# A change to a kernel

A Trainium2 kernel in raw Bass. Each change is traced through the code before it is run; then its result is given, and at the end why.

## The inputs

From the reference program:

~~~python
D_MODEL = 1024
BATCH = 1
SEQ = 1024
DEPTH = 1
D_MIX = 2 * D_MODEL
D_SSM = D_MIX // 2
SSM_HEAD_DIM = 64
SSM_HEADS = D_SSM // SSM_HEAD_DIM
SSM_GROUPS = 2
SSM_HEADS_PER_GROUP = SSM_HEADS // SSM_GROUPS
D_STATE = 128
D_CONV = 5
CHUNK = 128
D_XBC = D_SSM + 2 * SSM_GROUPS * D_STATE
D_ATTN = D_MIX - D_SSM
ATTN_HEADS = 8
ATTN_HEAD_DIM = D_ATTN // ATTN_HEADS // 2
ATTN_V_DIM = 2 * ATTN_HEAD_DIM
Q_BLOCK = 128
D_IN_PROJ = D_SSM + D_XBC + 2 * SSM_HEADS + 4 * D_ATTN
ALPHA = (2.0 * DEPTH) ** 0.25
BETA = (8.0 * DEPTH) ** -0.25
LN_EPS = 1e-5
RMS_EPS = 1e-5
_first_inputs = first_inputs
_narrow_inputs = first_inputs
CHUNK_2 = 64
D_MIX_2 = D_MODEL
HEAD_DIM = 64
GROUP_W = D_MIX_2 // 4
A_GROUPS = GROUP_W // HEAD_DIM
A_BLOCK = 128
B_HEADS = GROUP_W // HEAD_DIM
B_PREV_CHUNKS = 8
B_BAND = (B_PREV_CHUNKS + 1) * CHUNK_2
REL_CLIP = 128
C_HEADS = GROUP_W // HEAD_DIM
IDX_HEADS = 8
IDX_DIM = 64
TOPK_MAX = 256
T5_BUCKETS = 32
T5_MAX_DIST = 128
N_MEM = 256
def setup_inputs(seed=0):
    out = dict(first_inputs(seed))
    for name, value in second_inputs(seed + 1).items():
        if name != "x":
            out[name + "_2"] = value
    for name, value in third_inputs(seed + 2).items():
        if name != "x":
            out[name + "_3"] = value
    return out
def setup_inputs(seed=0):
    import zlib
    import numpy as np
    out = dict(_drawn_inputs(seed))
    spreads = {}
    factors = {'sinks_3': 2.82, 'norm_mlp_g_3': 2.714}
    for name, (base, spread) in spreads.items():
        noise = np.random.default_rng([zlib.crc32(name.encode()), seed]).standard_normal(out[name].shape)
        drawn = base * np.exp(spread * noise) if base else spread * noise
        out[name] = __import__('jax').numpy.asarray(drawn.astype(out[name].dtype))
    for name, factor in factors.items():
        out[name] = (out[name] * factor).astype(out[name].dtype)
    return out
~~~

## The kernel

This version passes the check below. Parts that the changes do not touch are left out, as marked.

~~~python
import math
from contextlib import ExitStack
import concourse.bass as bass
from concourse import mybir
P = 128
D = 1024
S = 1024
ST = S // P
KT = D // P
F32 = mybir.dt.float32
F32R = mybir.dt.float32r
ALU = mybir.AluOpType
# ... lines 13 to 16 left out
HD = 64
# ... lines 18 to 84 left out
class Transfers:
    def __init__(self, S, name, lanes, order=()):
        self.sems, self.values, self.n = [S[f"{name}{i}"] for i in range(lanes)], [0] * lanes, 0
        self.order = list(order)
        self.at = {x: (self.sems[i % lanes], 16 * (i // lanes + 1)) for i, x in enumerate(self.order)}
# ... lines 90 to 135 left out
    for half in range(2):
# ... lines 137 to 179 left out
    sp, S, L, dr, m = K.sp, K.S, K.loads, K.dr, K.p1
# ... lines 181 to 207 left out
def split_hi(K, item):
    a, S, m = K.a, K.S, K.p1
    a.wait_ge(*K.loads[("nat", item)])
    if item >= 4:
        a.wait_ge(S["nat_mm"], ST * (item // 2 - 1))
    a.activation(m.whi[item % 4], m.stage[item % 2], ACT.Copy).then_inc(S["nw_hi"], 1)
def split_lo(K, item):
    v, S, m = K.v, K.S, K.p1
    v.wait_ge(S["nw_hi"], item + 1)
    v.tensor_tensor(m.wlo[item % 4], m.stage[item % 2], m.whi[item % 4], ALU.subtract).then_inc(S["nw_lo"], 1)
def dve_norm(K):
    v, S, m = K.v, K.S, K.p1
# ... lines 220 to 225 left out
    def turned_lo(st):
        v.wait_ge(S["ln_hi"], st + 1)
        cols = slice(st * P, (st + 1) * P)
        v.tensor_tensor(K.hTlo[:, :, cols], by_k(K.pair[3]), K.hThi[:, :, cols], ALU.subtract).then_inc(S["ln_lo"], 1)
# ... lines 230 to 264 left out
    a, S, m = K.a, K.S, K.p1
# ... lines 266 to 288 left out
    pe, S, m = K.pe, K.S, K.p1
# ... lines 290 to 315 left out
def pool_norm(K):
    g, S, m = K.g, K.S, K.p1
    g.wait_ge(S["half"], 1)
    def saved(n):
        w, half = NAT[n // ST]
# ... lines 321 to 324 left out
    for st in range(ST):
        g.wait_ge(S["ln_var"], st + 1)
        s = K.stat[st][:, 14:15]
        g.tensor_tensor(s, s, K.half, ALU.pow).then_inc(S["ln_rstd"], 1)
# ... lines 329 to 343 left out
    for name, _, _ in ROW_KINDS:
# ... lines 345 to 354 left out
def act_item(K, n):
    if n >= len(ITEM0):
        return
    K.a.wait_ge(*K.loads[("item", n)])
# ... lines 359 to 363 left out
def dve_item(K, n):
# ... lines 365 to 367 left out
    K.v.tensor_tensor(K.it_lo[n % 2], K.it_stage[n % 2], K.it_hi[n % 2], ALU.subtract).then_inc(K.S["it_lo"], 1)
def item_quarter(K, n, pair, q):
    half, ks = q // 2, range(4 * (q % 2), 4 * (q % 2) + 4)
    ss = slice(half * 512, (half + 1) * 512)
# ... lines 372 to 379 left out
    sp, S, L, dr, m = K.sp, K.S, K.loads, K.dr, K.p2
# ... lines 381 to 397 left out
def pe_conv(K):
    pe, S, m = K.pe, K.S, K.p2
    def item(n):
# ... lines 401 to 442 left out
def act_conv(K):
    a, S, m = K.a, K.S, K.p2
# ... lines 445 to 453 left out
    for r in range(14):
# ... lines 455 to 467 left out
        if 0 <= silu < 12:
# ... lines 469 to 473 left out
            a.activation(to, m.acc[silu % 3], ACT.Silu, bias=K.convb[:, tile:tile + 1]).then_inc(S["conv_silu"], 1)
# ... lines 475 to 482 left out
        if r == 2:
# ... lines 484 to 486 left out
            a.activation(u, u, ACT.Exp, scale=-1.0).then_inc(S["dt_u"], 1)
# ... lines 488 to 495 left out
def dve_conv(K):
    v, S, vs, m = K.v, K.S, K.vs, K.p2
# ... lines 498 to 531 left out
    for r in range(12):
        tile = CONV_TILES[r]
        if r == 8:
# ... lines 535 to 537 left out
            v.tensor_tensor(K.to_end, K.bank[7][:, 0:256].rearrange("p (s n) -> p s n", s=ST), K.cum, ALU.subtract).then_inc(S["cum_sub"], 1)
# ... lines 539 to 568 left out
    g, S, m = K.g, K.S, K.p2
# ... lines 570 to 597 left out
    pe, S = K.pe, K.S
# ... lines 599 to 609 left out
def act_quarters(K, ks):
    a, S, qk = K.a, K.S, K.p3.qk
    for k in ks:
        x = k // 2
        if k % 2:
# ... lines 615 to 617 left out
            a.activation(qk[x % 3][0], K.bank[x % 2], ACT.Copy, scale=HD ** -0.5 if k // 4 % 2 == 0 else 1.0).then_inc(S["qk_hi"], 1)
        if k % 4 == 3:
            act_item(K, QK_ITEM + k // 4 + 2)
def dve_quarters(K, ks):
    v, S = K.v, K.S
    for k in ks:
        x = k // 2
        if k % 2:
# ... lines 626 to 628 left out
            hi, lo = K.p3.qk[x % 3]
            if k // 4 % 2 == 0:
                v.scalar_tensor_tensor(lo, K.bank[x % 2], HD ** -0.5, hi, ALU.mult, ALU.subtract).then_inc(S["qk_lo"], 1)
            else:
                v.tensor_tensor(lo, K.bank[x % 2], hi, ALU.subtract).then_inc(S["qk_lo"], 1)
# ... lines 634 to 636 left out
    sp, S, L, m = K.sp, K.S, K.loads, K.p3
# ... lines 638 to 661 left out
        for part in range(2):
# ... lines 663 to 684 left out
def pe_turned(K, c):
    pe, S, m = K.pe, K.S, K.p3
    pe.wait_ge(S["sc_misc"], K.misc_order.index(("turn", c)))
# ... lines 688 to 691 left out
def pe_scan(K):
    pe, S, m = K.pe, K.S, K.p3
# ... lines 694 to 707 left out
    def gathered(use, ch, scaled):
# ... lines 709 to 712 left out
        pe.wait_ge(S["sc_scaled"], scaled)
# ... lines 714 to 731 left out
        for half in range(2):
# ... lines 733 to 779 left out
    a, S, m = K.a, K.S, K.p3
# ... lines 781 to 784 left out
        for part, (table, mask) in enumerate(((K.dtA_hi, K.upper), (K.dtA_lo, K.upper), (K.dtA_hi, K.lower))):
# ... lines 786 to 834 left out
def pool_scan(K):
    g, S, m = K.g, K.S, K.p3
# ... lines 837 to 839 left out
    def scaled(r):
# ... lines 841 to 846 left out
        g.tensor_tensor(by_head(m.scaled), by_head(m.xs[r % 2]), per_head(K.dt_end, ch, d), ALU.mult).then_inc(S["sc_scaled"], 1)
    def weights(c, gr):
# ... lines 849 to 851 left out
        else:
            g.wait_ge(S["sc_misc"], K.misc_order.index(("cb", c)) + 1)
# ... lines 854 to 873 left out
    for c in range(ST + 1):
        if c < ST - 1:
            scaled(ST + c)
        if c:
            s = K.stat[c - 1][:, 2:4]
            g.wait_ge(S["sc_ms"], c)
            g.tensor_tensor(s, s, K.half.to_broadcast([P, 2]), ALU.pow).then_inc(S["sc_rms"], 1)
# ... lines 881 to 884 left out
        for done in range(c - 1, c) if 0 < c < ST - 1 else range(ST - 2, ST) if c == ST else ():
            g.wait_ge(S["sc_misc"], K.misc_order.index(("turn", done)) + 1)
            K.stores.start(g, ("y", done), K.yT_dram[0:KT, :, done * P:(done + 1) * P].rearrange("k p s -> p k s"), m.outT if done < ST - 1 else m.E)
def lambda_dots(K):
    v, S, lq = K.v, K.S, K.p4.lq
# ... lines 890 to 899 left out
def dve_scan(K):
    v, S, vs, m = K.v, K.S, K.vs, K.p3
# ... lines 902 to 910 left out
    def faded(use, ch, d):
        v.wait_ge(S["sc_m"], K.misc_order.index(use) + 1)
# ... lines 913 to 938 left out
        half = slice(gr * 512, (gr + 1) * 512)
# ... lines 940 to 957 left out
    v.tensor_tensor(K.dtA_lo, K.dtA, K.dtA_hi, ALU.subtract).then_inc(S["dtA_lo"], 1)
    for b in range(ST):
        ch = ST - 1 - b
        dve_quarters(K, QK_PLAN[b][0])
        if b:
# ... lines 963 to 966 left out
            v.wait_ge(S["sc_misc"], K.misc_order.index(("boff", b)) + 1)
# ... lines 968 to 981 left out
    for c in range(ST + 1):
# ... lines 983 to 988 left out
        if 0 < c < ST:
# ... lines 990 to 992 left out
            else:
                v.wait_ge(S["sc_m"], K.misc_order.index(("turn", c - 2)) + 1)
            v.tensor_tensor(by_head(m.y[c % 2]), by_head(K.pair[3]), per_head(K.from_start, c, 0), ALU.mult).then_inc(S["sc_misc"], 1)
        if c < ST:
# ... lines 997 to 999 left out
            if c:
                v.wait_ge(S["sc_misc"], K.misc_order.index(("off", c)) + 1)
# ... lines 1002 to 1017 left out
    S = K.S
# ... lines 1019 to 1022 left out
    for part in range(2):
# ... lines 1024 to 1026 left out
    sp, S, L, dr, m = K.sp, K.S, K.loads, K.dr, K.p4
# ... lines 1028 to 1045 left out
        for part in range(2):
# ... lines 1047 to 1049 left out
    for half in range(2):
# ... lines 1051 to 1061 left out
    pe, S, m = K.pe, K.S, K.p4
# ... lines 1063 to 1109 left out
def act_att(K):
    a, S, m = K.a, K.S, K.p4
    for r in range(UNITS + 5):
# ... lines 1113 to 1127 left out
        if r < UNITS:
            s = K.stat[r % 12]
            for i, mp in enumerate((m.map0[r % 3], m.map1[r % 2])):
                a.wait_ge(S["att_shift"], 2 * r + i + 1)
                a.activation(mp, mp, ACT.Exp, bias=s[:, i:i + 1], scale=-1.0, accum_out=s[:, 2 + i:3 + i]).then_inc(S["att_exp"], 1)
# ... lines 1133 to 1139 left out
    v, S, vs, m = K.v, K.S, K.vs, K.p4
# ... lines 1141 to 1187 left out
def pool_att(K):
    g, S, m = K.g, K.S, K.p4
    for u in range(UNITS + 1):
        if u < UNITS:
            s = K.stat[u % 12][:, 8:9]
            g.wait_ge(S["att_ms"], u + 1)
            g.tensor_tensor(s, s, K.half, ALU.pow).then_inc(S["att_root"], 1)
# ... lines 1195 to 1202 left out
    S = K.S
    e.wait_ge(S["att_y"], UNITS)
    e.wait_ge(S["att_yc"], UNITS)
    for half in range(14, 16):
# ... lines 1207 to 1209 left out
    sp, S, L, m = K.sp, K.S, K.loads, K.p5
# ... lines 1211 to 1222 left out
    a, S, m = K.a, K.S, K.p5
# ... lines 1224 to 1243 left out
def dve_group(K, g):
    v, S, m = K.v, K.S, K.p5
# ... lines 1246 to 1258 left out
    v.tensor_tensor(m.ylo[g % 2], m.ystage[g % 2], m.yhi[g % 2], ALU.subtract).then_inc(S["og_lo"], 1)
def sp_out1(K):
    sp, S, L, m = K.sp, K.S, K.loads, K.p5
# ... lines 1262 to 1279 left out
    pe, S, m = K.pe, K.S, K.p5
# ... lines 1281 to 1299 left out
    for n, kind in TAIL1:
# ... lines 1301 to 1317 left out
def act_out1(K):
    a, S, m = K.a, K.S, K.p5
# ... lines 1320 to 1324 left out
    for n, kind in TAIL1:
        if kind == "half":
            if n == 0:
                a.wait_ge(*K.loads["bcol"])
# ... lines 1329 to 1339 left out
def pool_out1(K):
    g, S, m = K.g, K.S, K.p5
    att_over(K, g)
    for st in range(ST):
        for i in range(2):
            g.wait_ge(S[("pj_var", "pj_var2")[i]], st + 1)
            s = K.stat[(2 * st + i) % 12][:, 14:15]
            g.tensor_tensor(s, s, K.half, ALU.pow).then_inc(S[("pj_std", "pj_std2")[i]], 1)
        g.wait_ge(S["pj_h2"], st + 1)
        K.stores.start(g, ("b1p", st), K.b2in_dram[st * P:(st + 1) * P, :], m.h2[st % 4])
def dve_out1(K):
    v, S, vs, m = K.v, K.S, K.vs, K.p5
# ... lines 1352 to 1393 left out
    v.wait_ge(*K.loads["bcol"])
    vs.mark(v.tensor_scalar(K.bcol8, K.bcol, HD ** -0.5, None, ALU.mult))
    v.wait_ge(vs.sem, vs.n)
    def low(st):
        cols = slice(st * P, (st + 1) * P)
        v.wait_ge(S["pj_hT"], st + 1)
        v.tensor_tensor(K.h2lo[:, :, cols], by_k(turn_pair(K, st)), K.h2hi[:, :, cols], ALU.subtract).then_inc(S["pj_hlo"], 1)
# ... lines 1401 to 1430 left out
EARLY_K = 6
# ... lines 1432 to 1436 left out
def act_part_y(K, q, out):
    a, S, o = K.a, K.S, K.project["b2p"]
    src, hi, _ = part_y(K, q, out)
# ... lines 1440 to 1448 left out
    a.activation(hi, src, ACT.Copy).then_inc(S["py_hi"], 1)
def dve_part_y(K, q, out):
    v, S = K.v, K.S
    src, hi, lo = part_y(K, q, out)
    v.wait_ge(*S.at("py_hi", 2 * q + out + 1))
    v.tensor_tensor(lo, src, hi, ALU.subtract).then_inc(S["py_lo"], 1)
def act_part_w(K, c):
    a, S, o = K.a, K.S, K.project["b2p"]
    ks = slice(K_ORDER[2 * c], K_ORDER[2 * c] + 2)
    for half in range(2):
# ... lines 1459 to 1461 left out
def dve_part_w(K, c):
    v, S, o = K.v, K.S, K.project["b2p"]
    ks = slice(K_ORDER[2 * c], K_ORDER[2 * c] + 2)
    for half in range(2):
        v.wait_ge(*S.at("pw_hi", 2 * c + half + 1))
        v.tensor_tensor(o.wlo[half][:, ks], o.w[half][:, ks], o.whi[half][:, ks], ALU.subtract).then_inc(S["pw_lo"], 1)
# ... lines 1468 to 1476 left out
    sp, S, L, o = K.sp, K.S, K.loads, K.project[p]
# ... lines 1478 to 1489 left out
def pe_project(K, p):
    pe, S, o = K.pe, K.S, K.project[p]
    for r in range(ST + 2):
# ... lines 1493 to 1500 left out
        if r < ST:
# ... lines 1502 to 1506 left out
            for c in range(KT // 2):
# ... lines 1508 to 1511 left out
                for half in range(2):
                    for j in (2 * c, 2 * c + 1):
                        hi = o.yhi[q % 2][:, j, cols]
                        lo = o.out_lo[:, j - EARLY_K, r * P:(r + 1) * P] if out else o.ylo[q][:, j, cols]
# ... lines 1516 to 1519 left out
def dve_project(K, p):
    v, S, vs, o = K.v, K.S, K.vs, K.project[p]
# ... lines 1522 to 1524 left out
    for r in range(ST + 1):
# ... lines 1526 to 1554 left out
        if r < ST:
# ... lines 1556 to 1562 left out
            if o.bias is not None:
                if r == 0:
                    v.wait_ge(*K.loads[(p, "bias")])
# ... lines 1566 to 1568 left out
    a, S, o = K.a, K.S, K.project[p]
# ... lines 1570 to 1588 left out
    g, S, o = K.g, K.S, K.project[p]
# ... lines 1590 to 1609 left out
    sp, S, L, dr, m = K.sp, K.S, K.loads, K.dr, K.p1
# ... lines 1611 to 1616 left out
    pe, S = K.pe, K.S
# ... lines 1618 to 1625 left out
def act_rows(K, i):
    a, S = K.a, K.S
    name, n, x, w, _ = row_pieces(K)[i]
# ... lines 1629 to 1631 left out
    sp, S, L = K.sp, K.S, K.loads
# ... lines 1633 to 1635 left out
    for name, _, _ in ROW_KINDS:
# ... lines 1637 to 1641 left out
    sp, S, L, m = K.sp, K.S, K.loads, K.p2
# ... lines 1643 to 1645 left out
    pe, S, m = K.pe, K.S, K.p2
# ... lines 1647 to 1661 left out
    a, S, m = K.a, K.S, K.p2
# ... lines 1663 to 1668 left out
def dve_memory(K):
    v, S, m = K.v, K.S, K.p2
    v.wait_ge(S["mem_hi"], 1)
    v.tensor_tensor(m.mk[1], K.bank[6], m.mk[0], ALU.subtract).then_inc(S["mem_lo"], 1)
def sp_memory_out(K):
    sp, S, L, m = K.sp, K.S, K.loads, K.p2
    sp.wait_ge(S["mem_lo"], 1)
    sp.wait_ge(S["mem_out"], 3)
    for part in range(2):
# ... lines 1678 to 1680 left out
    for part in range(2):
        e.wait_ge(*K.loads[("mk_out", part)])
    e.wait_ge(*K.loads["mv_out"])
ITEMS2 = [("ik", 0)] + [("iq", i) for i in range(4)] + [(k, i) for k in ("v", "u", "z", "bg", "mg", "dg", "bq", "bk", "bv", "mq", "dq", "dk", "dv") for i in range(2)]
COLS2 = {"u": 0, "v": 256, "z": 512, "bq": 768, "bk": 1024, "bv": 1280, "bg": 1536, "dq": 1792, "dk": 2048, "dv": 2304, "dg": 2560,
         "iq": 2816, "ik": 3328, "mq": 3400, "mg": 3656}
FIRST2 = 5
PARTED = ("ik", "iq", "bq", "bk", "mq", "dq", "dk")
# ... lines 1689 to 1696 stand in the diff
    return HD + IDX_HEADS if ITEMS2[n][0] == "ik" else P
def plan_two():
    quarters = [("q", x, part) for x in range(2 * FIRST2, len(HALVES2)) for part in range(2)]
    scores = [("s", n) for n in range(len(IDX_UNITS))]
    plan = [("iw",)]
    turns = {ITEM_AT[(k, i)]: (k, i) for k in ("v", "bv", "dv") for i in range(2)}
    due = []
    for c, q in enumerate(quarters):
# ... lines 1705 to 1712 left out
        n, half = HALVES2[q[1]]
        if q[2] and half and n in turns:
            due.append((c + 1, ("t",) + turns[n]))
        if q[2] and half and ITEMS2[n] == ("bg", 0):
            due += [(c, ("mix", 0)), (c + 2, ("mix", 1))]
    return plan + [event for _, event in due]
PLAN2 = plan_two()
MISC2 = [e for e in PLAN2 if e[0] in ("iw", "t", "mix")]
def stage_uses():
    return [(n, part) for n, (kind, _) in enumerate(ITEMS2) for part in range(1 if kind in "vuz" else 2 if kind in PARTED or kind in ("bv", "dv") else 1)]
USES2 = stage_uses()
RING2, SPARE2 = 6, 4
FIRST_USES = sum(n < FIRST2 for n, _ in USES2)
# ... lines 1726 to 1729 left out
def stage_free(K, e, n, part):
    j = USES2.index((n, part))
    if j < FIRST_USES:
        return
    m, was = USES2[j - (FIRST_USES if j < FIRST_USES + RING2 else RING2)]
    kind, i = ITEMS2[m]
    if kind in ("ik", "iq"):
        for to in range(2):
            e.wait_ge(*K.stores[("stack", m, was, to)])
    elif kind in ("u", "z"):
        e.wait_ge(K.S["sg_used"], 2 * i + (1 if kind == "u" else 2))
    elif kind == "v" or (kind in ("bv", "dv") and was == 0):
        e.wait_ge(K.S["p1_turned"], MISC2.index(("t", kind, i)) + 1)
    else:
        e.wait_ge(*K.stores[("pass", m, was)])
def row2(K, n, part, exact):
    return (K.t2.ring_r if exact else K.t2.ring)[stage_at(n, part)]
def weights2(K, n):
    m = K.t2
    return (m.hi_x[n - 2], m.lo_x[n - 2]) if 2 <= n < FIRST2 else (m.hi[n % 2], m.lo[n % 2])
def items_done(K, e, n):
    e.wait_ge(K.S["p1_mm"], HALF_AT[(n, 1)] + 1)
def sp_item2(K, n):
    if n >= len(ITEMS2):
        return
    kind, i = ITEMS2[n]
    m = rows_of(n)
    if n:
        K.sp.wait_ge(K.S["w2_lo"], n)
    K.loads.start(K.sp, ("item2", n), K.t2.stage[:, :, 0:m], columns(K.w2, COLS2[kind] + i * P, m))
def act_item2(K, n):
    a, m = K.a, rows_of(n)
    if n >= len(ITEMS2):
        return
# ... lines 1764 to 1772 stand in the diff
    if n >= len(ITEMS2):
# ... lines 1774 to 1791 stand in the diff
    n, half = HALVES2[x]
    if x in (FIRST2, FIRST2 + 1):
        return {FIRST2: 6, FIRST2 + 1: 5}[x]
    return n + 2 if n >= FIRST2 and half else None
def next_items():
    at, out = 0, {}
    for x in range(len(HALVES2)):
        n = following_item(x)
        if x == FIRST2 + 1:
            out[x] = [5, 6]
        elif x != FIRST2 and n is not None and n < len(ITEMS2):
            out[x] = [n]
    return out
SPLIT_AFTER = next_items()
def pe_half_quarter(K, x, part):
    pe, S, m = K.pe, K.S, K.t2
    n, half = HALVES2[x]
    hi, lo = weights2(K, n)
    w = rows_of(n)
    ss = slice(half * 512, (half + 1) * 512)
    if part == 0:
        if x < FIRST2 or (n >= FIRST2 and half == 0):
# ... lines 1814 to 1821 stand in the diff
            last = pe.matmul(K.bank[x % 2][0:w], a[:, k, 0:w], b[:, k, ss], start=part == 0 and i == 0, stop=part == 1 and i == 11)
            i += 1
    if part:
        last.then_inc(S["p1_mm"], 1)
GELU, SILU = ACT.Gelu_apprx_tanh, ACT.Silu
def act_half(K, x):
    a, S = K.a, K.S
    n, half = HALVES2[x]
    kind, i = ITEMS2[n]
    w, bank = rows_of(n), K.bank[x % 2]
# ... lines 1832 to 1860 stand in the diff
    sp, S, L, dr, m = K.sp, K.S, K.loads, K.dr, K.t2
    project_one_over(K, sp)
    L.start(sp, "sgu_g", m.g, rows(dr["a_ln_g_2"][0]))
    L.start(sp, "sgu_b", m.b, rows(dr["a_ln_b_2"][0]))
    L.start(sp, "sgu_ws", m.wsT, dr["a_ws_2_turned"])
    for kk in range(2):
        for r in range(2):
            L.start(sp, ("sgu_bs", kk, r), m.bs[r * HD:(r + 1) * HD, kk], rows(dr["a_bs_2"][0][2 * kk + r], HD))
    for n in range(FIRST2, len(ITEMS2)):
# ... lines 1870 to 1874 left out
        if n == ITEM_AT[("mq", 0)]:
            attention_queries(K, K.m_band, (2, 3))
        if n == ITEM_AT[("mq", 1)]:
# ... lines 1878 to 1880 left out
        if ITEMS2[n][0] in ("dq", "dk"):
            attention_keys(K, K.m_band, [n - ITEM_AT[("dq", 0)]])
def pe_two(K):
    pe, S, m = K.pe, K.S, K.t2
    pe.wait_ge(S["pj_hT"], ST)
    pe.wait_ge(S["pj_hlo"], ST)
    for x in range(FIRST2, 2 * FIRST2):
        for part in range(2):
            pe_half_quarter(K, x, part)
    for event in PLAN2:
# ... lines 1891 to 1907 left out
        else:
# ... lines 1909 to 1911 left out
            if event[0] == "iw":
                pe.wait_ge(S["p1_act"], HALF_AT[(0, 1)] + 1)
                for st in range(ST):
                    last = pe.transpose(K.bank[6][:, st * IDX_HEADS:(st + 1) * IDX_HEADS], m.iwT[HD:HD + IDX_HEADS, st * P:(st + 1) * P], K.eye[HD:HD + IDX_HEADS, HD:HD + IDX_HEADS])
            elif event[0] == "t":
                n = ITEM_AT[event[1:]]
                pe.wait_ge(S["p1_act"], HALF_AT[(n, 1)] + 1)
# ... lines 1919 to 1928 left out
def act_two(K):
    a, S, m = K.a, K.S, K.t2
    for x in range(FIRST2, 2 * FIRST2):
        act_half(K, x)
    for event in PLAN2:
# ... lines 1934 to 1942 left out
        elif event[0] in ("iw", "t"):
            a.wait_ge(S["p1_turned"], misc2(K, event) + 1)
            if event[0] == "iw":
                a.activation(K.iw.rearrange("p s h -> p (s h)"), K.bank[6][:, 0:ST * IDX_HEADS], ACT.Copy, scale=(IDX_HEADS * HD) ** -0.5).then_inc(S["p1_read"], 1)
# ... lines 1947 to 1949 left out
            else:
                n = ITEM_AT[event[1:]]
                stage_free(K, a, n, 1)
                a.activation(row2(K, n, 1, False), K.pair[3], ACT.Copy).then_inc(S["p1_read"], 1)
def sgu_norm(K):
    v, S, vs, m = K.v, K.S, K.vs, K.t2
# ... lines 1956 to 1963 left out
    v.tensor_scalar(m.rstd, m.stats[:, :, 7], LN_EPS, None, ALU.add).then_inc(S["sgu_var"], 1)
    for name in ("sgu_g", "sgu_b"):
        v.wait_ge(*K.loads[name])
    v.wait_ge(S["sgu_std"], 1)
    for st in range(ST):
        vs.mark(v.scalar_tensor_tensor(m.vn[:, st], m.vn[:, st], m.stats[:, st, 6:7], m.g, ALU.subtract, ALU.mult))
        v.wait_ge(vs.sem, vs.n)
        v.scalar_tensor_tensor(m.vn[:, st], m.vn[:, st], m.rstd[:, st:st + 1], m.b, ALU.mult, ALU.add).then_inc(S["sgu_vn"], 1)
        if st % 2:
            yield
class TopK:
    def __init__(self, K):
        self.K, self.steps = K, self.run()
        self.cost = [2 * (t + 1) * P / 960 + 0.2 for t in range(2, ST) for _ in range(TOPK // 8 + 1)]
        self.credit = 0.0
    def run(self):
        K = self.K
        v, S, vs = K.v, K.S, K.vs
        for t, view in K.sel.items():
            v.wait_ge(S["sel"], t - 1)
            for i in range(TOPK // 8):
                top = K.tops[i % 2]
                vs.mark(v.max(top, view))
                v.wait_ge(vs.sem, vs.n)
                vs.mark(v.match_replace(view, top, view, TAKEN))
# ... lines 1989 to 1997 left out
    def pump(self, us, scored):
        self.credit += us
        while self.cost and self.credit >= self.cost[0] and ST - 1 - (len(self.cost) - 1) // (TOPK // 8 + 1) <= scored:
            self.credit -= self.cost[0]
            self.step()
        self.credit = min(self.credit, 4.0)
def dve_two(K, top):
    v, S, vs, m = K.v, K.S, K.vs, K.t2
    for x in range(FIRST2, 2 * FIRST2):
        dve_half(K, x)
    norm, scored = iter(()), 0
    for event in PLAN2:
# ... lines 2010 to 2022 stand in the diff
            width = (t + 1) * P
            r, wcol, sel = m.relu[n % 3][:, 0:width], K.iw[:, t, h:h + 1], K.sel[t]
            if n == 0:
                v.wait_ge(S["p1_read"], misc2(K, ("iw",)) + 1)
            v.wait_ge(S["ix_relu"], n + 1)
            top.credit -= 0.4
# ... lines 2029 to 2033 left out
            if h == IDX_HEADS - 1:
                v.wait_ge(S["ix_add"], n + 1)
                v.memset(sel[0:HD, width - HD:width], MASKED).then_inc(S["sel"], 1)
                scored = t
        elif event[0] == "mix":
            kk = event[1]
            for _ in norm:
# ... lines 2041 to 2047 left out
            for kind in ("u", "z"):
                n = ITEM_AT[(kind, kk)]
                v.wait_ge(S["p1_act"], HALF_AT[(n, 1)] + 1)
                v.tensor_tensor(y, y, row2(K, n, 0, False), ALU.mult).then_inc(S["sg_used"], 1)
                v.wait_ge(S["sg_used"], 2 * kk + (1 if kind == "u" else 2))
def pool_two_first(K):
    g, S, m = K.g, K.S, K.t2
    project_one_over(K, g)
# ... lines 2056 to 2062 stand in the diff
                    out, rr = m.ik[part][to * HD:(to + 1) * HD], slice(0, HD)
                else:
                    out, rr = m.iq[2 * ITEMS2[n][1] + to][part * HD:(part + 1) * HD], slice(to * HD, (to + 1) * HD)
                K.stores.start(g, ("stack", n, part, to), out.bitcast(F32), src[rr].bitcast(F32))
        for item in SPLIT_AFTER.get(x, ()):
            pool_item2(K, item)
def pool_two(K):
    g, S, m = K.g, K.S, K.t2
    pool_two_first(K)
    for event in PLAN2:
        if event[0] == "q" and event[2]:
# ... lines 2074 to 2093 stand in the diff
            K.stores.start(g, ("pass", n, 1), K.pass_dram[event[1]][:, :, event[2] * P:(event[2] + 1) * P].rearrange("s p e -> p s e"), row2(K, n, 1, False).rearrange("p (s e) -> p s e", e=P))
        elif event[0] == "mix":
            kk = event[1]
            g.wait_ge(S["sg_used"], 2 * kk + 2)
            K.stores.start(g, ("b2y", kk), K.yT2_dram[kk], m.mixed[kk])
def store_order_two():
    order = [("stack", n, part, to) for n in range(FIRST2) for part in range(2) for to in range(2)]
    for event in PLAN2:
        if event[0] == "q" and event[2]:
            n, half = HALVES2[event[1]]
            kind, _ = ITEMS2[n]
# ... lines 2105 to 2114 left out
        for part in ([1] if kind in ("bv", "dv") else range(PASSED[kind])):
# ... lines 2116 to 2118 left out
def attention_queries(K, A, heads=range(4)):
    sp, L = K.sp, K.loads
    pass_stored(K, sp, A.kind + "q")
    for h in heads:
        rr = slice(h % 2 * HD, (h % 2 + 1) * HD)
        for part in range(2):
            L.start(sp, (A.kind, "q", h, part), A.q[h][part * HD:(part + 1) * HD].bitcast(F32), K.pass_dram[A.kind + "q"][h // 2, part][rr])
def attention_keys(K, A, heads=range(4)):
# ... lines 2127 to 2133 left out
        for part in range(2):
# ... lines 2135 to 2153 left out
def sp_attend(K):
    sp, S, L = K.sp, K.S, K.loads
    sp.wait_ge(S["p1_mm"], len(HALVES2))
# ... lines 2157 to 2167 left out
    for half in range(2):
        L.start(sp, ("b2p", "w", half), o.w[half], o.w_dram[:, half * 512:(half + 1) * 512].rearrange("(k p) n -> p k n", p=P))
    for q in range(2):
        sp_quarter(K, q)
def stage_of(K, u):
    return (K.m_band, K.m_mem, K.m_dsa)[u // A_UNITS], u % A_UNITS % 4, u % A_UNITS // 4
# ... lines 2174 to 2180 stand in the diff
        if u < ALL_UNITS:
            A, h, t = stage_of(K, u)
            bank, before = C.score_banks[u]
            width = C.widths[u]
            if t == 0:
                for part in range(2):
# ... lines 2187 to 2205 left out
        if u >= 0:
# ... lines 2207 to 2214 left out
            products(pe, out, [(val, C.turned[u % 3][:, i]) for i, val in enumerate(A.vals(h, t))]).then_inc(S["at_av"], 1)
def act_attend(K):
    a, S, C = K.a, K.S, K.attend
    for r in range(ALL_UNITS + 3):
        u = r - 1
        if 0 <= u < ALL_UNITS:
            e, s = C.maps[u % 4][:, 0:C.widths[u]], K.stat[u % 12]
            a.wait_ge(S["at_one"], u + 1)
            a.activation(e, e, ACT.Copy, scale=s[:, 2:3]).then_inc(S["at_scaled"], 1)
        u = r
        if u < ALL_UNITS:
            a.wait_ge(S["at_shift"], u + 1)
            e, s = C.maps[u % 4][:, 0:C.widths[u]], K.stat[u % 12]
            a.activation(e, e, ACT.Exp, bias=s[:, 0:1], scale=-1.0, accum_out=s[:, 1:2]).then_inc(S["at_exp"], 1)
# ... lines 2229 to 2237 left out
def dve_attend(K, top):
    v, S, vs, C = K.v, K.S, K.vs, K.attend
    def row_free(i):
        n, part = USES2[-RING2:][i]
        if ITEMS2[n][0] in ("bv", "dv") and part == 0:
            v.wait_ge(S["p1_turned"], misc2(K, ("t",) + ITEMS2[n]) + 1)
        else:
            v.wait_ge(*K.stores[("pass", n, part)])
    for r in range(ALL_UNITS + 6):
        u = r
        if u < ALL_UNITS:
            A, h, t = stage_of(K, u)
# ... lines 2250 to 2256 stand in the diff
            width = C.widths[u]
            e, s = C.maps[u % 4][:, 0:width], K.stat[u % 12]
            bias, bank = A.bias(h, t), bank_span(K, C.score_banks[u][0], width)
            if t == 0 and bias is not None:
                v.wait_ge(*K.loads[(A.kind, "table", h)])
                tab, x = A.table[:, h], (BAND if A.kind == "b" else S_LEN)
# ... lines 2263 to 2267 left out
            if A.sel and t in K.sel:
                n = 4 * (t - 2) + h
                v.wait_ge(S["at_mask"], n + 1)
                bias = C.mask[n % 2][:, 0:width]
# ... lines 2272 to 2276 left out
            if bias is None:
                v.tensor_scalar(e, bank, -1.0, 3e38, ALU.mult, ALU.min, accum_out=s[:, 0:1]).then_inc(S["at_shift"], 1)
            else:
                v.tensor_tensor_reduce(e, bank, bias, -1.0, 3e38, ALU.add, ALU.min, s[:, 0:1]).then_inc(S["at_shift"], 1)
# ... lines 2281 to 2294 left out
def pool_attend(K):
    g, S, C = K.g, K.S, K.attend
    def mask(n):
        if not 0 <= n < 4 * len(K.sel):
            return
        A, t, h = K.m_dsa, 2 + n // 4, n % 4
# ... lines 2301 to 2308 left out
        g.tensor_tensor(C.mask[n % 2][:, 0:(t + 1) * P], A.bias(h, t), K.sel[t], ALU.add).then_inc(S["at_mask"], 1)
    g.wait_ge(S["half"], 2)
    for u in range(ALL_UNITS):
        if u < ALL_UNITS:
            s = K.stat[u % 12]
            g.wait_ge(S["at_exp"], u + 1)
            g.tensor_tensor(s[:, 2:3], s[:, 1:2], K.minus, ALU.pow).then_inc(S["at_one"], 1)
        mask(u + 2 - K.m_dsa.u0 - 8)
        if u in (A_UNITS + 4, 2 * A_UNITS + 4):
            A = stage_of(K, u - 5)[0]
# ... lines 2319 to 2326 left out
    at, before, out = 0, {}, []
    for i, n in enumerate(sizes):
        at += at % n
        bank = lo + at % (hi - lo)
        at += n
        prior = [before[b] for b in range(bank, bank + n) if b in before]
# ... lines 2333 to 2339 left out
    for _ in range(n):
        next(steps, None)
NH, NKV, W2 = 8, 2, 512
HV = KT // 2
PAD3 = CONV3 - 1
def tap_steps(K):
    v, S, vs, m = K.v, K.S, K.vs, K.m3
# ... lines 2347 to 2363 left out
    sp, S, L, dr, m = K.sp, K.S, K.loads, K.dr, K.m3
# ... lines 2365 to 2381 left out
def pe_gate(K):
    pe, S, m = K.pe, K.S, K.m3
    project_over(K, pe, "b2p")
    for i in range(4):
# ... lines 2386 to 2395 left out
        for h in (2 * i, 2 * i + 1):
# ... lines 2397 to 2401 left out
            products(pe, K.bank[4 + h % 4][:, 0:WIN_LEN], [(m.tab[:, h:h + 1].to_broadcast([32, P]), m.hot)]).then_inc(S["win_mm"], 1)
def act_gate(K):
    a, S, m = K.a, K.S, K.m3
# ... lines 2405 to 2416 left out
    g, S, m = K.g, K.S, K.m3
# ... lines 2418 to 2426 left out
def dve_gate(K, taps):
    v, S, vs, m = K.v, K.S, K.vs, K.m3
# ... lines 2429 to 2444 left out
    v.tensor_tensor(m.bias, m.bias, over(m.win, 1, NH), ALU.add).then_inc(S["g3_small"], 1)
def pe_qkv3(K):
    pe, S, m = K.pe, K.S, K.m3
# ... lines 2448 to 2463 left out
def act_qkv3(K):
    a, S, m = K.a, K.S, K.m3
    a.wait_ge(S["q3_edge"], 2)
    for r in range(ST + 2):
# ... lines 2468 to 2475 left out
        if r < ST:
# ... lines 2477 to 2484 left out
            a.activation(m.sq[r % 3], pair[:, 0:640], ACT.Square, scale=HD ** -0.5).then_inc(S["q3_sq"], 1)
# ... lines 2486 to 2488 left out
    v, S, vs, m = K.v, K.S, K.vs, K.m3
# ... lines 2490 to 2518 left out
    pe, S, m, n = K.pe, K.S, K.m3, mix_number(st)
# ... lines 2520 to 2523 left out
    pe, S, m = K.pe, K.S, K.m3
# ... lines 2525 to 2560 left out
    a, S, m, n = K.a, K.S, K.m3, mix_number(st)
# ... lines 2562 to 2573 left out
        c, half, ks = place
# ... lines 2575 to 2577 left out
def dve_out_weights(K, r):
    place = out_weights(K, r, K.v)
    if place:
        c, half, ks = place
        K.v.wait_ge(*K.S.at("o3_whi", c + 1))
        K.v.tensor_tensor(K.m4.wlo[half][:, ks], K.slot[1 + half][:, ks], K.m4.whi[half][:, ks], ALU.subtract).then_inc(K.S["o3_wlo"], 1)
# ... lines 2584 to 2588 left out
def dve_parts(K, st):
    m, mixT = K.m4, K.m3.mixT
    K.v.wait_ge(*K.S.at("n3_mix", 2 * st + 1))
    K.v.tensor_tensor(mix_lo(K, st)[:, 0:HV], mixT[:, 0:HV, st * P:(st + 1) * P], m.mhi[st % 2][:, 0:HV], ALU.subtract).then_inc(K.S["n3_mlo"], 1)
def act_window(K):
    a, S, m = K.a, K.S, K.m3
    N = ST * NH
    for r in range(N + 2):
# ... lines 2597 to 2608 left out
        if u < N:
            h, st, n, _ = window(u)
            s, e = K.stat[(2 * st) % 12], m.maps[u % 4][:, 0:n * P]
            a.wait_ge(*S.at("wn_shift", u + 1))
            a.activation(e, e, ACT.Exp, bias=s[:, h:h + 1], scale=-1.0, accum_out=s[:, 8 + h:9 + h]).then_inc(S["wn_exp"], 1)
# ... lines 2614 to 2627 left out
    g, S = K.g, K.S
# ... lines 2629 to 2639 left out
    v, S, m = K.v, K.S, K.m3
# ... lines 2641 to 2644 left out
    v, S, m = K.v, K.S, K.m3
# ... lines 2646 to 2653 left out
def dve_window(K, taps):
    v, S, vs, m, c = K.v, K.S, K.vs, K.m3, K.m3n
# ... lines 2656 to 2661 left out
    for r in range(N + 1):
# ... lines 2663 to 2666 left out
        if u < N:
            h, st, n, _ = window(u)
# ... lines 2669 to 2674 left out
            if h == NH - 1:
                v.wait_ge(*S.at("wn_exp", u + 1))
                v.tensor_tensor(s[:, 0:NH], s[:, 0:NH], m.neg_sink, ALU.subtract).then_inc(S["wn_sink"], 1)
# ... lines 2678 to 2703 left out
    sp, S, L, n, m = K.sp, K.S, K.loads, K.m3n, K.m4
# ... lines 2705 to 2716 left out
def pe_out3(K):
    pe, S, n, m = K.pe, K.S, K.m3n, K.m4
# ... lines 2719 to 2725 left out
    def part(r, conv):
        hi, lo, first = m.mhi[r % 2], mix_lo(K, r), HV if conv else 0
        pe.wait_ge(*S.at("n3_mlo", 2 * r + conv + 1))
        for half in range(2):
# ... lines 2730 to 2754 left out
def act_out3(K):
    a, S, n, m = K.a, K.S, K.m3n, K.m4
# ... lines 2757 to 2768 left out
    for r in range(ST + 2):
# ... lines 2770 to 2775 left out
        if st >= 0:
            a.wait_ge(*S.at("o3_turned", st + 1))
            a.activation(m.hi[:, :, st * P:(st + 1) * P], by_k(K.pair[2]), ACT.Copy).then_inc(S["o3_hi"], 1)
def pool_out3(K):
    g, S, n = K.g, K.S, K.m3n
# ... lines 2781 to 2794 left out
def dve_out3(K):
    v, S, vs, n, m = K.v, K.S, K.vs, K.m3n, K.m4
# ... lines 2797 to 2807 left out
    def mixed(st):
# ... lines 2809 to 2811 left out
        v.tensor_tensor(mix_lo(K, st)[:, HV:KT], by_k(K.bank[6 + st % 2]), m.mhi[st % 2][:, HV:KT], ALU.subtract).then_inc(S["n3_mlo"], 1)
# ... lines 2813 to 2828 left out
    for r in range(ST + 2):
# ... lines 2830 to 2850 left out
        if st >= 0:
            v.wait_ge(*S.at("o3_hi", st + 1))
            cols = slice(st * P, (st + 1) * P)
            v.tensor_tensor(m.lo[:, :, cols], by_k(K.pair[2]), m.hi[:, :, cols], ALU.subtract).then_inc(S["o3_lo"], 1)
# ... lines 2855 to 2863 left out
    kind, fb, i = K.mlp_uses[n - 4]
    return K.S.at("ml_relu", FB * fb + i + 1) if kind == "up" else K.S.at("ml_acc", ST * fb + i + 1)
def item_source(K, n):
    kind, fb = ITEMS[n]
# ... lines 2868 to 2873 left out
    sp, S, L, m = K.sp, K.S, K.loads, K.m5
# ... lines 2875 to 2877 left out
def pe_mlp(K):
    pe, S, m = K.pe, K.S, K.m5
    pe.wait_ge(*S.at("o3_lo", ST))
    for n, (kind, fb) in enumerate(ITEMS):
        hi, lo = item_tiles(m.whi[n % 2], n), item_tiles(m.wlo[n % 2], n)
        pe.wait_ge(*S.at("ml_wlo", n + 1))
        act_hi, act_lo = m.act[fb % 3]
        if kind == "up":
            for f in range(FB):
                pair, cols = K.pair[K.mlp_uses.index((kind, fb, f)) % 4], slice(f * P, (f + 1) * P)
                pe.wait_ge(*mlp_emptied(K, (kind, fb, f)))
                for half in range(2):
                    ss = slice(half * 512, (half + 1) * 512)
                    last = parts_products(pe, pair[:, ss], [((hi[:, k, cols], lo[:, k, cols]), (K.m4.hi[:, k, ss], K.m4.lo[:, k, ss])) for k in range(KT)])
                last.then_inc(S["ml_up"], 1)
        else:
            pe.wait_ge(*S.at("ml_alo", FB * (fb + 1)))
            for st in range(ST):
                pair, cols = K.pair[K.mlp_uses.index((kind, fb, st)) % 4], slice(st * P, (st + 1) * P)
                pe.wait_ge(*mlp_emptied(K, (kind, fb, st)))
                for half in range(2):
                    ss = slice(half * 512, (half + 1) * 512)
                    last = parts_products(pe, pair[:, ss], [((act_hi[:, k, cols], act_lo[:, k, cols]), (hi[:, k, ss], lo[:, k, ss])) for k in range(FB)])
                last.then_inc(S["ml_down"], 1)
def weights_split(K, n, hi, lo):
    e, S, m = (K.a if hi else K.v), K.S, K.m5
    if n >= len(ITEMS):
        return
    if hi:
# ... lines 2907 to 2910 left out
        e.activation(m.whi[n % 2], m.stage[n % 2], ACT.Copy).then_inc(S["ml_whi"], 1)
    if lo:
        e.wait_ge(*S.at("ml_whi", n + 1))
        e.tensor_tensor(m.wlo[n % 2], m.stage[n % 2], m.whi[n % 2], ALU.subtract).then_inc(S["ml_wlo"], 1)
def act_mlp(K):
    a, S, m = K.a, K.S, K.m5
    a.wait_ge(*S.at("o3_lo", ST))
    weights_split(K, 0, True, False)
    for n, (kind, fb) in enumerate(ITEMS):
# ... lines 2920 to 2935 left out
def dve_mlp(K):
    v, S, m = K.v, K.S, K.m5
    v.wait_ge(*S.at("o3_lo", ST))
    weights_split(K, 0, False, True)
    for n, (kind, fb) in enumerate(ITEMS):
        if kind == "up":
            for f in range(FB):
# ... lines 2943 to 2947 left out
                v.tensor_tensor(m.act[fb % 3][1][:, f], tmp, m.act[fb % 3][0][:, f], ALU.subtract).then_inc(S["ml_alo"], 1)
# ... lines 2949 to 2968 left out
def block_one_memory(nc, K):
    dram = lambda name, shape, dtype=F32: nc.dram_tensor(name, shape, dtype).ap()
    K.h_dram, K.xs_dram, K.yb_dram = dram("h_spill", (S_LEN, D)), dram("x_spill", (ST, P, D)), dram("y_backward", (ST, P, D))
    K.nat_dram = {w: dram(f"{w}_spill", (ST, P, D)) for w in "zvg"}
    K.qk_dram, K.yT_dram = dram("qk_spill", (2 * A_HEADS, 2, P, S_LEN)), dram("yT_spill", (2 * KT, P, S_LEN))
    top = Space(nc, "b1", K.slots0, TOP)
    K.hThi, K.hTlo = top.take("hThi", [P, KT, S_LEN], F32R), top.take("hTlo", [P, KT, S_LEN], F32R)
    narrow0 = top.at
    a, m = Space(nc, "b1ln", narrow0, TOP), Part()
    K.p1 = m
    m.stage = a.several("stage", 2, [P, 4, 512])
# ... lines 2980 to 2986 left out
    K.row_dram = {name: dram(f"{name}_row", (n, length)) for name, n, length in ROW_KINDS}
    K.wide_dram = {name: dram(f"{name}_wide", (n, P, length)) for name, n, length in ROW_KINDS}
    a = Space(nc, "b1item", narrow0, TOP)
    K.it_stage, K.it_hi, K.it_lo = a.several("stage", 2, [P, KT, P]), a.several("hi", 2, [P, KT, P], F32R), a.several("lo", 2, [P, KT, P], F32R)
    rest0 = a.at
    a, m = Space(nc, "b1ssm", rest0, TOP), Part()
    K.p2 = m
    K.BT, K.CT, K.B = a.take("BT", [P, GROUPS, S_LEN]), a.take("CT", [P, GROUPS, S_LEN]), a.take("B", [P, ST, GROUPS * STATE])
    steps0 = a.at
    steps = [a.take(n, [P, ST, 2 * HEADS]) for n in ("dt", "dtA", "cum", "to_end", "from_start", "carry", "dt_end", "spare")]
    K.dt, K.dtA, K.cum, K.to_end, K.from_start, K.carry, K.dt_end, K.spare = steps
    K.dtA_hi, K.dtA_lo = (Space(nc, "b1dtA", steps0 + i * 4 * ST * 2 * HEADS, TOP).take(n, [P, ST, 2 * HEADS], F32R) for i, n in ((2, "hi"), (3, "lo")))
    K.bias32, K.A32, K.Dsk = a.take("bias32", [P, 32]), a.take("A32", [P, 32]), a.take("Dsk", [P, HEADS])
# ... lines 3000 to 3036 left out
def block_two_memory(nc, K):
# ... lines 3038 to 3068 left out
    def stage(kind, order, k0, last):
        A = Part()
# ... lines 3071 to 3086 left out
    C = K.attend = Part()
# ... lines 3088 to 3242 left out
def vector_program(K):
# ... lines 3244 to 3248 left out
    top = TopK(K)
# ... lines 3250 to 3313 left out
~~~

## The check

Each version is built for the chip and then run in the instruction-level simulator with its race detector on. The run must end, and the outputs must be finite and agree with the reference within bounds. A version can fail by a data race, a semaphore race, a deadlock, NaN or inf, wrong values, a read of memory that it has not written, or a refusal by the build. The simulator fills memory that was never written with NaN and refuses most reads of bytes that still belong to an earlier tile.

## Change 1, to the kernel above

~~~diff
--- before.py
+++ after.py
@@ -1689,8 +1689,8 @@
 PASSED = {"bq": 2, "bk": 2, "mq": 2, "dq": 2, "dk": 2, "bg": 1, "mg": 1, "dg": 1, "bv": 1, "dv": 1}
 HALVES2 = [(n, 0) for n in range(FIRST2)] + [(n, 1) for n in range(FIRST2)] + [(n, h) for n in range(FIRST2, len(ITEMS2)) for h in range(2)]
 HALF_AT = {nh: x for x, nh in enumerate(HALVES2)}
-PARTED_BY = [sum(ITEMS2[n][0] in PARTED for n, _ in HALVES2[:x + 1]) for x in range(len(HALVES2))]
 ITEM_AT = {item: n for n, item in enumerate(ITEMS2)}
+LOW_BY_POOL = [n for n, (kind, _) in enumerate(ITEMS2) if n >= FIRST2 and kind in PARTED]
 IDX_UNITS = [(t, h) for t in range(2, ST) for h in range(IDX_HEADS)]
 LATE2 = 3
 def rows_of(n):
@@ -1764,9 +1764,6 @@
     if n >= FIRST2:
         items_done(K, a, {5: 1, 6: 0}.get(n, n - 2))
     a.wait_ge(*K.loads[("item2", n)])
-    scaled = [i for i, item in enumerate(ITEMS2) if item[0] in ("bq", "mq", "dq")]
-    if n in scaled:
-        a.wait_ge(K.S["w2_scaled"], scaled.index(n) + 1)
     a.activation(weights2(K, n)[0][:, :, 0:m], K.t2.stage[:, :, 0:m], ACT.Copy).then_inc(K.S["w2_hi"], 1)
 def dve_item2(K, n):
     v, m = K.v, rows_of(n)
@@ -1774,18 +1771,11 @@
         return
     hi, lo = (w[:, :, 0:m] for w in weights2(K, n))
     v.wait_ge(K.S["w2_hi"], n + 1)
-    if ITEMS2[n][0] in ("bq", "mq", "dq"):
-        v.scalar_tensor_tensor(lo, K.t2.stage[:, :, 0:m], HD ** -0.5, hi, ALU.mult, ALU.subtract).then_inc(K.S["w2_lo"], 1)
-    else:
-        v.tensor_tensor(lo, K.t2.stage[:, :, 0:m], hi, ALU.subtract).then_inc(K.S["w2_lo"], 1)
+    v.tensor_tensor(lo, K.t2.stage[:, :, 0:m], hi, ALU.subtract).then_inc(K.S["w2_lo"], 1)
 def pool_item2(K, n):
     g, m = K.g, K.t2
     w = rows_of(n)
     hi, lo = (x[:, :, 0:w] for x in weights2(K, n))
-    if ITEMS2[n][0] in ("bq", "mq", "dq"):
-        g.wait_ge(*K.loads[("item2", n)])
-        g.tensor_scalar(m.stage[:, :, 0:w], m.stage[:, :, 0:w], HD ** -0.5, None, ALU.mult).then_inc(K.S["w2_scaled"], 1)
-        g.wait_ge(K.S["w2_scaled"], [i for i, item in enumerate(ITEMS2) if item[0] in ("bq", "mq", "dq")].index(n) + 1)
     g.wait_ge(K.S["w2_hi"], n + 1)
     g.tensor_tensor(lo, m.stage[:, :, 0:w], hi, ALU.subtract).then_inc(K.S["w2_lo"], 1)
 def following_item(x):
@@ -1814,8 +1804,8 @@
             pe.wait_ge(S["w2_lo"], n + 1)
         if x >= 2:
             pe.wait_ge(S["p1_act"], x - 1)
-            if ITEMS2[HALVES2[x - 2][0]][0] in PARTED:
-                pe.wait_ge(S["p1_dve"], PARTED_BY[x - 2])
+            if x - 2 < 2 * FIRST2:
+                pe.wait_ge(S["p1_dve"], x - 1)
     i = 0
     for k in range(4 * part, 4 * part + 4):
         for a, b in ((hi, K.h2hi), (hi, K.h2lo), (lo, K.h2hi)):
@@ -1832,29 +1822,34 @@
     ss = slice(half * 512, (half + 1) * 512)
     if half == 0:
         stage_free(K, a, n, 0)
+        if n in LOW_BY_POOL:
+            stage_free(K, a, n, 1)
     a.wait_ge(S["p1_mm"], x + 1)
     if kind == "ik":
         a.activation(K.t2.iwT[HD:w, ss], bank[HD:w], ACT.Identity, bias=K.bcol[HD:w, n:n + 1])
-    bias = (K.bcol8 if kind in ("bq", "mq", "dq") else K.bcol)[0:w, n:n + 1]
+    scaled = kind in ("bq", "mq", "dq")
+    bias, scale = (K.bcol8 if scaled else K.bcol)[0:w, n:n + 1], HD ** -0.5 if scaled else 1.0
     func = GELU if kind in ("u", "v") else SILU if kind in ("z", "bg", "mg", "dg") else ACT.Identity
-    a.activation(row2(K, n, 0, kind in PARTED)[0:w, ss], bank[0:w], func, bias=bias).then_inc(S["p1_act"], 1)
+    if n in LOW_BY_POOL:
+        a.activation(row2(K, n, 1, False)[:, ss], bank, func, bias=bias, scale=scale)
+    a.activation(row2(K, n, 0, kind in PARTED)[0:w, ss], bank[0:w], func, bias=bias, scale=scale).then_inc(S["p1_act"], 1)
     for item in SPLIT_AFTER.get(x, ()):
         act_item2(K, item)
 def dve_half(K, x):
     v, S = K.v, K.S
     n, half = HALVES2[x]
-    kind, i = ITEMS2[n]
-    if kind in PARTED:
-        w = rows_of(n)
-        ss = slice(half * 512, (half + 1) * 512)
-        if half == 0:
-            stage_free(K, v, n, 1)
-        v.wait_ge(S["p1_act"], x + 1)
-        bias = (K.bcol8 if kind in ("bq", "mq", "dq") else K.bcol)[0:w, n:n + 1]
-        v.scalar_tensor_tensor(row2(K, n, 1, True)[0:w, ss], K.bank[x % 2][0:w], bias, row2(K, n, 0, True)[0:w, ss], ALU.add, ALU.subtract).then_inc(S["p1_dve"], 1)
-    if x < FIRST2:
-        for item in SPLIT_AFTER.get(x, ()):
-            dve_item2(K, item)
+    w = rows_of(n)
+    ss = slice(half * 512, (half + 1) * 512)
+    if half == 0:
+        stage_free(K, v, n, 1)
+    v.wait_ge(S["p1_act"], x + 1)
+    v.scalar_tensor_tensor(row2(K, n, 1, True)[0:w, ss], K.bank[x % 2][0:w], K.bcol[0:w, n:n + 1], row2(K, n, 0, True)[0:w, ss], ALU.add, ALU.subtract).then_inc(S["p1_dve"], 1)
+def pool_low(K, n):
+    g, S = K.g, K.S
+    i = LOW_BY_POOL.index(n)
+    g.wait_ge(S["p1_act"], HALF_AT[(n, 1)] + 1)
+    g.tensor_tensor(row2(K, n, 1, True), row2(K, n, 1, False), row2(K, n, 0, True), ALU.subtract).then_inc(S["row_lo"], 1)
+    g.wait_ge(S["row_lo"], i + 1)
 def misc2(K, event):
     return MISC2.index(event)
 def sp_two(K):
@@ -2010,13 +2005,12 @@
         if event[0] == "q":
             x, part = event[1:]
             if part:
-                dve_half(K, x)
                 if HALVES2[x] == (ITEM_AT[("u", 0)], 1):
                     v.wait_ge(*K.loads["sgu_ws"])
                     v.memset(m.wsT[HD:P, :, 0:HD], 0.0).then_inc(S["sgu_ws"], 1)
                     norm = sgu_norm(K)
             next(norm, None)
-            top.pump(1.9, scored)
+            top.pump(1.9 if scored < ST - 1 else 2.3, scored)
         elif event[0] == "s":
             n = event[1]
             t, h = IDX_UNITS[n]
@@ -2056,7 +2050,7 @@
     for n in range(FIRST2):
         x = HALF_AT[(n, 1)]
         for part in range(2):
-            g.wait_ge(S["p1_dve"] if part else S["p1_act"], PARTED_BY[x] if part else x + 1)
+            g.wait_ge(S["p1_dve"] if part else S["p1_act"], x + 1)
             src = row2(K, n, part, True)
             for to in range(2):
                 if ITEMS2[n][0] == "ik":
@@ -2074,20 +2068,21 @@
             n, half = HALVES2[event[1]]
             kind, i = ITEMS2[n]
             x = event[1]
+            if half and ITEMS2[n] == ("u", 0):
+                g.wait_ge(S["sgu_var"], 1)
+                g.tensor_tensor(m.rstd, m.rstd, K.half.to_broadcast([P, ST]), ALU.pow).then_inc(S["sgu_std"], 1)
+            for item in SPLIT_AFTER.get(x, ()):
+                pool_item2(K, item)
+            if half and n in LOW_BY_POOL:
+                pool_low(K, n)
             if half and kind in PASSED and kind not in ("bv", "dv"):
                 for part in range(PASSED[kind]):
                     if kind in PARTED:
-                        g.wait_ge(S["p1_dve"], PARTED_BY[x])
                         src = row2(K, n, part, True).bitcast(F32)
                     else:
                         g.wait_ge(S["p1_act"], x + 1)
                         src = row2(K, n, 0, False)
                     K.stores.start(g, ("pass", n, part), K.pass_dram[kind][i, part], src)
-            if half and ITEMS2[n] == ("u", 0):
-                g.wait_ge(S["sgu_var"], 1)
-                g.tensor_tensor(m.rstd, m.rstd, K.half.to_broadcast([P, ST]), ALU.pow).then_inc(S["sgu_std"], 1)
-            for item in SPLIT_AFTER.get(x, ()):
-                pool_item2(K, item)
         elif event[0] == "t" and event[1] != "v":
             n = ITEM_AT[event[1:]]
             g.wait_ge(S["p1_read"], misc2(K, event) + 1)
@@ -2174,7 +2169,6 @@
 def pe_attend(K):
     pe, S, C = K.pe, K.S, K.attend
     pe.wait_ge(S["p1_act"], len(HALVES2))
-    pe.wait_ge(S["p1_dve"], PARTED_BY[-1])
     pe.wait_ge(S["p1_read"], len(MISC2))
     for r in range(ALL_UNITS + 4):
         u = r
@@ -2250,7 +2244,7 @@
             if A.sel and h == 0:
                 while t in K.sel and t not in K.chosen:
                     top.step()
-            top.pump({"b": 2.0, "m": 2.0, "d": 1.5}[A.kind], ST - 1)
+            top.pump({"b": 1.2, "m": 1.2, "d": 1.8}[A.kind], ST - 1)
         u = r
         if u < ALL_UNITS:
             A, h, t = stage_of(K, u)
~~~

### Trace

1. Hunks in order.
 - Tables: `PARTED_BY` goes, and `LOW_BY_POOL` lists the PARTED items from 5 up.
 - `act_item2`, `dve_item2`, `pool_item2`: the scaling of the stage by `HD ** -0.5` and `w2_scaled` go.
 - `pe_half_quarter`: the `p1_dve` wait becomes x - 1, only for x - 2 < 10.
 - `act_half`: a second activation into the part 1 row (fp32 view), a second `stage_free`, and a `scale`.
 - `dve_half`: now serves only items 0 to 4; its nested split loop goes.
 - `pool_low`: new, in place on the part 1 row, semaphore `row_lo`.
 - `dve_two`: no `dve_half` in the plan; pump amount changed.
 - `pool_two_first`: `p1_dve` wait is x + 1.
 - `pool_two`: items first, then `pool_low`, then stores.
 - `pe_attend`: final `p1_dve` wait gone. `dve_attend`: pump amounts.

2. Numbering. `ITEMS2` has 31 entries: ik 0, iq 1-4, v 5-6, u 7-8, z 9-10, bg 11-12, mg 13-14, dg 15-16, bq 17-18, bk 19-20, bv 21-22, mq 23-24, dq 25-26, dk 27-28, dv 29-30. Halves x = 0..4 are (x, 0), 5..9 are (x - 5, 1), and from 10 up x = 2n + half, to 61. `LOW_BY_POOL` = 17, 18, 19, 20, 23, 24, 25, 26, 27, 28, ten entries in ascending order.

3. Does scaling move correctly? Before, the stage was multiplied by 1/8 and bias was `bcol8`. Now the weights are unscaled and ACT computes func(scale * in + bias) with scale 1/8 and `bcol8`, for bq, mq, dq with Identity. The result is bank/8 + bias/8, the same value; 1/8 is a power of two. Both activations carry the same scale and bias. Items 0 to 4 have no scaled kind, so `K.bcol` in `dve_half` is right.

4. Is the removed loop under `if x < FIRST2` needed? For x = 0..4, `following_item(x)` gets n = x, half = 0 and returns None, so `SPLIT_AFTER` has no such keys. The loop emitted nothing. x = 6 gives [5, 6], issued by ACT in `act_half` and by Pool in `pool_two_first`. Items from 5 up are split by Pool as before.

5. Stage buffer. Item n is loaded after `w2_lo` >= n. ACT reads the stage after `loads[("item2", n)]`, and Pool reads it after `w2_hi` >= n + 1, then increments `w2_lo`. Without the in-place scale nobody writes the stage between load and last read. Pool's lo write follows ACT's `items_done`, through `w2_hi`. No `w2_scaled` wait is left in the printed lines.

6. `p1_dve` counts. The DVE now increments for x = 0..9 only, reaching 10. PE at x = 2 waits 1; at x = 11, x - 2 = 9 < 10, waits 10; at x = 12 it waits for nothing from DVE. Pool in `pool_two_first` waits 6 to 10 for x = 5..9. All these equal the old `PARTED_BY` values, since items 0..4 are all PARTED. No wait exceeds 10.

7. Bank reuse. Can PE at x = 36 overwrite bank 0 while x = 34 is still read? Readers of x = 34 are the two activations. PE waits `p1_act` >= 35, incremented by the second. The Trainium skill's PSUM page states that ScalarE's queue is strict FIFO and engine-attached updates fire on completion, so the first, unincremented read is covered. In `pe_attend`, `p1_act` >= 62 covers all ACT reads in `act_half`, and PE had already seen `p1_dve` 10 at x = 11.

8. `pool_low` operands. Item 17, x = 34 and 35: ACT writes `row2(K, 17, 1, False)[:, ss]` for both 512-column halves, and row 0 in the F32R view. Pool waits `p1_act` >= 36, so all 1024 columns of both rows exist. It subtracts elementwise in SBUF, reading the fp32 view that ACT wrote and writing the F32R view of the same bytes. The output at each element needs only that element; equal start and equal width leave no shifted overlap. Pool touches no PSUM. The value is full minus rounded high, matching the old bank + bias - hi, up to fp32 rounding.

9. The store. `g.wait_ge(S["row_lo"], i + 1)` with i = 0 for 17, 4 for 23, 9 for 28 gives targets 1 to 10, one increment each from Pool. Stores are issued by Pool after this wait, so both parts are complete; part 0 is also covered by `p1_act`. The store reads the F32R view, the name that was last written.

10. Slot reuse of part 1. Uses: items 0-4 take 0-9, v 10-11, u 12-13, z 14-15, bg to dg 16-21, bq 22-25, bk 26-29, bv 30-33, mq 34-37, dq 38-41, dk 42-45, dv 46-49. ACT now writes part 1 first, so does it wait? At half 0 `stage_free(K, a, n, 1)` runs. Item 17 (22, 23) waits for stores of bg 0 and 1. Item 20 (28, 29) waits for both stores of 17. Item 24 (36, 37) waits for `p1_turned` of bv 0 and ("pass", 21, 1). The last, item 28 (44, 45), waits for uses 38, 39, the stores of 25. Pool's overwrite follows ACT's by `p1_act`. The other part 1 writer, the "t" event, also calls `stage_free`.

11. Can the new ACT wait deadlock? Item 24 starts at x = 48. ("pass", 21, 1) comes at the "t" event due from x = 43 part 1: quarter count 67, due 68, during x = 44. The placement lines of `plan_two` are left out, but the due number lies far before x = 48. At ACT's x = 40, item 17's stores are needed; Pool issues them at x = 35, after `pool_item2(19)` (ACT's split in the same event), and `pool_low(17)`. The load of 19 needs only `w2_lo` 19, from item 18 split at x = 33. Each wait points to an earlier event, so no cycle appears.

12. Reordering in `pool_two`. For u 0 at x = 15 the `sgu_std` step still precedes `pool_item2(9)`, and u is not in `PASSED`. Store order across events is unchanged. Moving items in front of stores adds no semaphore target that depends on those stores, as ACT needs them only at later halves.

13. Waits lost by DVE. `dve_half` did nothing between x = 10 and x = 33, so DVE lost waits only for PARTED halves from 34. Its remaining work there waits `sel`. The mix events fall near x = 23 and keep their own `p1_act` waits. In `dve_attend`, `row_free` waits stores of uses 44, 45, 47 and the turn for 46; the stores of 44 and 45 come after `row_lo` 10. So Pool's write to the ring is closed before the maps overwrite it.

14. Pump. More or fewer steps change only where `top.step()` lands. The `scored` test still guards dve_two, and in attention `while t in K.sel and t not in K.chosen` forces completion. Could slower pumping deadlock with Pool's mask? Pool raises `at_one` for u before `mask`; DVE reaches the forced steps without needing a mask of that t. The step's tail is left out; no printed line ties it to the pump amount.

15. Name `row_lo`. It replaces `w2_scaled`, so the number of semaphores does not grow. How `S` creates its entries is left out, and nothing printed shows a list that must contain the name.

16. Weighing. The riskiest access is ACT's new write to the part 1 row, followed by Pool's in-place subtraction. It is closed in front by `stage_free(K, a, n, 1)`, in the middle by `g.wait_ge(S["p1_act"], HALF_AT[(n, 1)] + 1)` and behind by the `row_lo` wait before the store. Counts, values and order agree on the printed lines; what remains open is the hidden semaphore table and the plan placement. The forecast is that the version passes.

Verdict before the run: it passes the check (chance of passing: 87 in 100).

### Result

The version passed the check. It also gave the right result on a Trainium2 chip.

## Why change 1 passed

A near version failed with a data race:

~~~text
RaceCondition: Single-core race (core 0)
WRITE(b2h_wlo1_221) without proper synchronization with prior op WRITE(b2h_wlo1_221) which is DVE instruction #1265, but this WRITE is only synchronized with DVE instructions through #1264.
Prior Instruction I-25007 : DVE TensorTensor wait:S[w2_hi]>=6 out=[dt.float32r@b2h_wlo1_221_set:[[1024, 128], [1, 1024]]] in=[dt.float32@b2h_stage_217_set:[[1024, 128], [1, 1024]], dt.float32r@b2h_whi1_219_set:[[1024, 128], [1, 1024]]] op=AluOpType.subtract  update:S[w2_lo]++1
[cut]
~~~

From that version to this one:

~~~diff
--- before.py
+++ after.py
@@ -1845,6 +1845,4 @@
     v.wait_ge(S["p1_act"], x + 1)
     v.scalar_tensor_tensor(row2(K, n, 1, True)[0:w, ss], K.bank[x % 2][0:w], K.bcol[0:w, n:n + 1], row2(K, n, 0, True)[0:w, ss], ALU.add, ALU.subtract).then_inc(S["p1_dve"], 1)
-    for item in SPLIT_AFTER.get(x, ()):
-        dve_item2(K, item)
 def pool_low(K, n):
     g, S = K.g, K.S
~~~

The easiest place to break is item splitting during the first ten halves. `next_items` gives `SPLIT_AFTER` the key x = 6 with items [5, 6]. `act_half` makes the high parts, and `pool_two_first` calls `pool_item2` for the low parts.

The kernel before the change had a DVE loop under `if x < FIRST2:`. There x is 0 to 4, none of which is a key, so that loop emitted nothing. The near version lost the guard but kept the loop. `dve_half(K, 6)` then also ran `dve_item2(K, 5)`, which waits `w2_hi` >= 6 and writes `b2h_wlo1_221`. Those are the wait and output in the message. The second writer is cut off; it is likely Pool's `pool_item2` for item 5. Both wait only on `w2_hi`, and both would increment `w2_lo`.

The deciding rule is the message's: two writes of the same bytes by different engines must be synchronized. This version deletes the whole loop, leaving Pool as the sole writer of `lo` for items 5 and 6.

The new part 1 row is closed separately. `stage_free(K, a, n, 1)` precedes ACT's write, `g.wait_ge(S["p1_act"], HALF_AT[(n, 1)] + 1)` precedes the subtraction, and the `row_lo` wait precedes the store. ACT's first read of the bank is covered by the second activation's increment, since the Trainium skill's PSUM page calls ScalarE strict FIFO.

The trace in hindsight. The forecast was right. Step 4 decided the near version's hazard: x = 6 gives [5, 6] and "The loop emitted nothing" for x = 0 to 4. Steps 6 to 10 closed the new row and the bank reuse. Recounting gives 31 items, 62 halves, ten `LOW_BY_POOL` entries, `p1_dve` ending at 10, uses 44 and 45 for item 28, and due number 68; all agree. Step 15 (`row_lo` in the semaphore table), step 11 (plan placement) and step 14 (pump tail) rested partly on left-out lines. The pass settles that the name is accepted and that no deadlock or race follows in the run.

To carry over. When a guard around a split or copy loop is removed as the function's range is narrowed, list the loop's keys against the new range and check that no other engine already issues the same items.
